# A change to a kernel

A Trainium2 kernel in raw Bass. Each change is traced through the code before it is run; then its result is given, and at the end why.

## The inputs

From the reference program:

~~~python
D_MODEL = 2048
BATCH = 1
SEQ = 256
DEPTH = 1
DEC_BATCH = 8
DEC_SEQ = 8
PAST_LEN = 256
PAGE_SIZE = 128
F32 = jnp.float32
N_META = 16
RMS_EPS = 1e-6
M_H = 4
M_DK = 128
M_DV = 256
M_CHUNK = 64
F_BIAS_INIT = 3.0
A_H = 8
A_DH = 128
IDX_H = 16
IDX_D = 64
TOPK_MAX = 256
Q_BLOCK = 128
REL_BUCKETS = 32
REL_MAX_DIST = 128
PEER_H = 8
PEER_DQ = 256
N_KEYS = 128
N_EXPERTS = N_KEYS * N_KEYS
PEER_TOPK = 16
PEER_BLOCK = 128
IN_SPLITS = (M_H * M_DK, M_H * M_DK, M_H * M_DV, M_H * M_DV, M_H, M_H,
             A_H * A_DH, A_H * A_DH, A_H * A_DH, IDX_H * IDX_D, IDX_D, IDX_H)
P_IN = sum(IN_SPLITS)
MIX = M_H * M_DV + A_H * A_DH
kernel_name = 'mlstm_dsa_peer_hybrid_step'
_drawn_inputs = setup_inputs
def setup_inputs(seed: int = 0) -> dict:
    key = jax.random.key(seed)
    ks = jax.random.split(key, 24)
    n_pages = PAST_LEN // PAGE_SIZE
    n_used = DEC_BATCH * n_pages
    n_pool = n_used + max(1, n_used // 4)
    def nrm(k, shape, s):
        return jax.random.normal(k, shape, F32) * s
    page_table = jax.random.permutation(ks[8], n_pool)[:n_used].reshape(DEC_BATCH, n_pages).astype(jnp.int32)
    return {
        'x_prompt': nrm(ks[0], (BATCH, SEQ, D_MODEL), 1.0),
        'x_sample': nrm(ks[1], (DEC_BATCH, DEC_SEQ, D_MODEL), 1.0),
        'cache_k': nrm(ks[2], (DEPTH, n_pool, PAGE_SIZE, A_H, A_DH), 1.0),
        'cache_v': nrm(ks[3], (DEPTH, n_pool, PAGE_SIZE, A_H, A_DH), 1.0),
        'cache_kidx': nrm(ks[4], (DEPTH, n_pool, PAGE_SIZE, IDX_D), 1.0),
        'state_C': nrm(ks[5], (DEPTH, DEC_BATCH, M_H, M_DK, M_DV), 0.1),
        'state_n': nrm(ks[6], (DEPTH, DEC_BATCH, M_H, M_DK), 0.1),
        'state_m': nrm(ks[7], (DEPTH, DEC_BATCH, M_H), 1.0),
        'page_table': page_table,
        'meta_tokens': nrm(ks[9], (N_META, D_MODEL), 1.0),
        'rel_bias': nrm(ks[10], (REL_BUCKETS, A_H), 0.5),
        'final_norm_g': 1.0 + nrm(ks[11], (D_MODEL,), 0.02),
        'norm1_g': 1.0 + nrm(ks[12], (DEPTH, D_MODEL), 0.02),
        'w_in': nrm(ks[13], (DEPTH, D_MODEL, P_IN), D_MODEL ** -0.5),
        'b_i': nrm(ks[14], (DEPTH, M_H), 0.1),
        'b_f': F_BIAS_INIT + nrm(ks[15], (DEPTH, M_H), 0.1),
        'mh_norm_g': 1.0 + nrm(ks[16], (DEPTH, M_H * M_DV), 0.02),
        'w_out': nrm(ks[17], (DEPTH, MIX, D_MODEL), MIX ** -0.5),
        'norm2_g': 1.0 + nrm(ks[18], (DEPTH, D_MODEL), 0.02),
        'peer_wq': nrm(ks[19], (DEPTH, D_MODEL, PEER_H * PEER_DQ), D_MODEL ** -0.5),
        'peer_k1': nrm(ks[20], (DEPTH, PEER_H, N_KEYS, PEER_DQ // 2), (PEER_DQ // 2) ** -0.5),
        'peer_k2': nrm(ks[21], (DEPTH, PEER_H, N_KEYS, PEER_DQ // 2), (PEER_DQ // 2) ** -0.5),
        'peer_u': nrm(ks[22], (DEPTH, N_EXPERTS, D_MODEL), D_MODEL ** -0.5),
        'peer_v': nrm(ks[23], (DEPTH, N_EXPERTS, D_MODEL), PEER_H ** -0.5),
    }
def setup_inputs(seed=0):
    import zlib
    import numpy as np
    out = dict(_drawn_inputs(seed))
    spreads = {}
    factors = {'final_norm_g': 8.423, 'b_f': 8.0, 'mh_norm_g': 3.107, 'norm2_g': 3.274}
    for name, (base, spread) in spreads.items():
        noise = np.random.default_rng([zlib.crc32(name.encode()), seed]).standard_normal(out[name].shape)
        drawn = base * np.exp(spread * noise) if base else spread * noise
        out[name] = __import__('jax').numpy.asarray(drawn.astype(out[name].dtype))
    for name, factor in factors.items():
        out[name] = (out[name] * factor).astype(out[name].dtype)
    return out
~~~

## The kernel

This version passes the check below. Parts that the changes do not touch are left out, as marked.

~~~python
from contextlib import ExitStack
import numpy as np
import concourse.bass as bass
from concourse import mybir
ALU = mybir.AluOpType
ACT = mybir.ActivationFunctionType
F32 = mybir.dt.float32
I32 = mybir.dt.int32
U32 = mybir.dt.uint32
FR = mybir.dt.float32r
AX_X = mybir.AxisListType.X
P = 128
D = 2048
KC = D // P
META, SEQ, SB, ST = 16, 256, 8, 8
TP = META + SEQ
TS = SB * ST
# ... lines 18 to 21 left out
IH, ID = 16, 64
# ... lines 23 to 25 left out
KS = PAST + ST
QW = AH * ST // 2
QG = AH // 2 * (QW + ST)
NK = 128
PH, PK = 8, 16
BUCKETS = 32
# ... lines 32 to 40 left out
SLOTS = [*range(J_IQ, J_IQ + 8), *range(J_IQ)]
IX_FIRST = 18
NO_META = {*range(J_MQ, J_MQ + 4), *range(J_MO, J_MO + 8), *range(J_AQ, J_AQ + 8), *range(J_IQ, J_IQ + 8)}
NAT = [(0, 128), (128, 128), (256, 16), (TP, TS)]
XTILES = [(0, 128), (128, 128), (256, 80)]
# ... lines 46 to 52 stand in the diff
POINTS_B = 2 * KC + 3 + 4 + 2 * KC + 1 + 8
LD = 256
SMALL_LOADS = 11
SM_W = (128, 80)
SM = 208
def bucket_of(rel):
    rel = np.maximum(rel, 0)
    half = BUCKETS // 2
    nf = np.maximum(rel, 1).astype(np.float32)
    scale = np.float32(np.log(128 / half))
    large = half + (np.log(nf / np.float32(half)).astype(np.float32) / scale * np.float32(BUCKETS - half)).astype(np.int32)
    return np.where(rel < half, rel, np.minimum(large, BUCKETS - 1))
# ... lines 65 to 88 left out
    at, packed, col = {}, [], 0
    for name, a in out.items():
        at[name] = (col, a.shape)
# ... lines 92 to 94 left out
def plan_jobs():
    jobs = []
    for i in range(3):
        jobs += [("x", i, q) for q in range(KC // 4)]
    early = [(key, n % 8) for n, key in enumerate(jobs)] + [(("gcols",), 4), (("bias", 0), 5), (("bias", 1), 6)] + [(("bt", h), 4 + h % 4) for h in range(AH)]
    early += [(("wcol",), 4)] + [(("ix", *divmod(k, IH)), 4 + (k + 1) % 4) for k in range(2 * IH)]
    jobs = [("natki",)]
    jobs += [("nat", i, q) for i in range(4) for q in range(7)]
    jobs += [("cols",), ("n0",), ("bs",)]
    for h in range(MH):
        jobs += [("mR", h)] + [("mS", h, j) for j in range(3)]
        jobs += [("sR", h), ("sW", h), ("sS", h)]
        jobs += [("mN", h, 0), ("mN", h, 1), ("mC", h), ("sN", h), ("mT", h, 0), ("mT", h, 1)]
        for b in range(SB):
            jobs += [("sC", h, b)]
        jobs += [("sT", h)]
    jobs += [("nout",)]
    for i in range(2):
        jobs += [("wrep",)] if i else []
        for h in range(AH + 3):
            jobs += [("aL", i, h)] if h < AH else []
            jobs += [("sI", h)] if h < SB and i else []
            jobs += [("aP", i, h - 2)] if 2 <= h < AH + 2 else []
            jobs += [("sScore",)] if h == AH and i else []
            jobs += [("aO", i, h - 3)] if h >= 3 else []
    jobs = early + [(key, n % 8) for n, key in enumerate(jobs)]
    lane = 0
    for q in range(SB + 2):
        for key, at_ in (("sL", q), ("sP", q - 1)):
            if 0 <= at_ < SB:
                jobs.append(((key, at_), lane % 6))
                lane += 1
    jobs.append((("sQ",), lane % 6))
    jobs += [(("sO",), 6), (("sT2",), 5)]
    query_jobs = lambda t: [(("qt", t, 0), 0), (("qt", t, 1), 1), (("pS", t, 0), 2), (("qt", t, 2), 3), (("pS", t, 1), 0),
# ... lines 130 to 137 stand in the diff
    for n, (key, b) in enumerate(jobs):
        order[key], home[key], turn[key] = n, b, used[b]
        used[b] += 1
    return order, home, turn
def build(nc, a, o, consts, const_at):
# ... lines 143 to 145 left out
    def at(name, offset, shape, dt=F32):
        return nc.alloc_sbuf_tensor_at(name, shape, dt, offset=base + offset, align_bytes=4)
# ... lines 148 to 150 left out
    ROUNDS = [PH * PK, PH * PK, PH * PK // 2]
    FIRST = [0, PH * PK, 2 * PH * PK]
    TOTAL = sum(ROUNDS)
    COLS = [P, P, TS]
    def tile_of(r):
        t = 0 if r < FIRST[1] else 1 if r < FIRST[2] else 2
# ... lines 157 to 175 stand in the diff
                k, f = row % KC, row // KC
                if r < NW:
                    full_read(sp, 2 * KC - 1)
                else:
                    last = r - NW
# ... lines 181 to 203 stand in the diff
            sp.dma_start(h1[2][TS * n:TS * n + TS, :], xs).then_inc(S["xr_in"], 16)
        broadcast(gf, a["final_norm_g"], "gf_in")
        weight_rows(a["w_out"][0], 2)
        weight_rows(a["peer_wq"][0], 3)
        for t in range(2):
            sp.wait_ge(S["y_done"], t + 1)
            out(yp[P * t:P * t + P], h1[t][:])
        for d in range(4):
            part = slice(512 * d, 512 * d + 512)
            sp.wait_ge(S["y_done"], 3 + d)
            out(ys[:, part], h1[2][0:TS, part])
    def tail_tensor(pe, open_bank, close, flip):
        def add_rows(r):
            t, j = tile_of(r)
            w = COLS[t]
            if j == 0:
                if t == 0:
                    banks_idle(pe, ("pS", 0, 3), range(4, 8))
                elif t == 1:
                    banks_idle(pe, ("pS", 2, 3), range(4))
                elif t == 2:
# ... lines 225 to 228 left out
            pe.wait_ge(row_in[r % NG], 16 * (r // NG + 1))
            for d in range(4):
                mm = pe.matmul(accs[t][d][0:w, :], diag[r % ND][:, 0:w], rows_in[r % NG][:, D + 512 * d:D + 512 * d + 512],
# ... lines 232 to 239 left out
        def query(t, q, what):
            b = open_bank((what, t, q))
            evacuated(pe, (("wq" if what == "qt" else "qt"), t, q))
            for n in range(4):
                part = slice((4 * q + n) * P, (4 * q + n + 1) * P)
                if what == "qt":
                    mm = flip(b[:, n * P:(n + 1) * P], qqn[t][:, part], P)
# ... lines 247 to 296 stand in the diff
                for k in range(KC):
                    r = 2 * KC * (part - 2) + KC * f + k
                    pe.wait_ge(wk_in[r % NW], 16 * (r // NW + 1))
                    for n in range(2):
                        for d in range(2):
                            mm = pe.matmul(outs[n][d][:], lhs[n][:, k, :], wk[r % NW][:, 512 * d:512 * d + 512], start=(k == 0), stop=(k == KC - 1))
                            if k == KC - 1:
                                close(mm)
                    if k < KC - 1:
                        mm.then_inc(S["wk_used"], 1)
                    beside()
        def project(g, beside):
# ... lines 309 to 311 left out
            product(2 * g, (mixB, mix2), beside)
            for _ in range(3):
                beside()
            for t in tiles:
                for q in range(4):
                    b = open_bank(("xt", t, q))
                    pe.wait_ge(S["x2n_done"], 4 * t + q + 1)
                    for n in range(4):
                        mm = flip(b[:, n * P:(n + 1) * P], x2n[t][:, (4 * q + n) * P:(4 * q + n + 1) * P], P)
                    close(mm)
# ... lines 322 to 330 stand in the diff
            beside()
            for t in tiles:
                for q, what in ((0, "qt"), (1, "qt"), (0, "pS"), (2, "qt"), (1, "pS"), (3, "qt"), (2, "pS"), (3, "pS")):
                    query(t, q, what)
                    if what == "pS":
                        beside()
        project(0, lambda: None)
        point, done = [0], [0]
        def beside():
            point[0] += 1
            while done[0] < rounds_by(point[0]) - 1:
                add_rows(done[0])
                done[0] += 1
        project(1, beside)
        while done[0] < TOTAL:
# ... lines 346 to 358 stand in the diff
            nc.scalar.activation(gate[t][:, h, :], gate[t][:, h, :], ACT.Exp, accum_out=gsum[t][:, h:h + 1]).then_inc(S["gate_exp"], 1)
        def row_squares(t):
            w = COLS[t]
            act.wait_ge(S["acc_done"], FIRST[t] + ROUNDS[t])
# ... lines 363 to 377 left out
        def evacuate(key, dst):
            b = take(act, key)
            give(nc.scalar.copy(dst, b[:] if len(dst.shape) == 2 else b[:].rearrange("p (n w) -> p n w", n=4)), key)
        def project(g, beside):
            tiles = ((0,), (1, 2))[g]
            def squares_of(t, d):
                evacuated(act, ("wo", t, d))
                part = slice(512 * d, 512 * d + 512)
                return nc.scalar.activation(x2n[t][:, part], h1[t][:, part], ACT.Square, accum_out=nst[t][:, d:d + 1])
            if g == 0:
                for n in range(3, KC):
                    weight_high(act, n)
# ... lines 390 to 392 left out
                for n in range(KC, KC + 2):
                    weight_high(act, n)
# ... lines 395 to 397 left out
            else:
                for f in range(2):
                    for _ in range(KC):
                        beside()
# ... lines 402 to 405 left out
            beside()
# ... lines 407 to 410 left out
            beside()
            beside()
            for t in tiles:
                for q in range(4):
                    if g:
                        evacuate(("xt", t, q), x2T[t][:, 4 * q:4 * q + 4, :])
                    else:
                        b = take(act, ("xt", 0, q))
                        nc.scalar.copy(lh[:, 4 * q:4 * q + 4, :], b[:].rearrange("p (n w) -> p n w", n=4)).then_inc(S["lhs_hi"], 1)
# ... lines 420 to 433 stand in the diff
                    for _ in range(KC):
                        beside()
                    if f == 0:
                        act.wait_ge(S["e_done"], PH)
                    for t in tiles:
                        for d in range(2 * f, 2 * f + 2):
                            evacuate(("wq", t, d), qqn[t][:, 512 * d:512 * d + 512])
            beside()
            for t in tiles:
                for q, what in ((0, "qt"), (1, "qt"), (0, "pS"), (2, "qt"), (1, "pS"), (3, "qt"), (2, "pS"), (3, "pS")):
                    evacuate((what, t, q), (x2T if what == "qt" else sc)[t][:, 4 * q:4 * q + 4, :])
                    if what == "pS":
                        beside()
# ... lines 447 to 449 left out
        gate_at = {HSTEPS * h - 1: (0, h) for h in range(1, PH)}
        for t in (1, 2):
            gate_at.update({POINTS_B + HSTEPS * (PH * (t - 1) + h) + 5: (t, h) for h in range(PH)})
        def beside():
            point[0] += 1
            while done[0] < min(rounds_by(point[0]), TOTAL):
                one_gelu(done[0])
                done[0] += 1
            if point[0] in gate_at:
                exp_gate(*gate_at[point[0]])
        project(1, beside)
        while done[0] < TOTAL:
            beside()
        nc.scalar.activation(nst[0][:, 6:7], ident[:, 0:1], ACT.Sqrt)
# ... lines 464 to 470 stand in the diff
            ids = expert2 if t == 2 else expert[t]
            for j in range(ROUNDS[t]):
# ... lines 473 to 478 stand in the diff
                                             in_offset=bass.IndirectOffsetOnAxis(ap=ids[:, j:j + 1], axis=0)).then_inc(row_in[r % NG], 16)
    def tail_vector(dve, link):
        rows3 = lambda v: v.rearrange("p (k a) -> p k a", a=1).to_broadcast([P, PK, PK])
        cols3 = lambda v: v.rearrange("p (a k) -> p a k", a=1).to_broadcast([P, PK, PK])
        def top_pair(tops, places, src):
            link(nc.vector.max(tops[:, 0:8], src))
            link(nc.vector.max_index(places[:, 0:8], tops[:, 0:8], src))
        def next_pair(tops, places, src):
            link(nc.vector.match_replace(src, tops[:, 0:8], src, GONE))
            link(nc.vector.max(tops[:, 8:16], src))
            link(nc.vector.max_index(places[:, 8:16], tops[:, 8:16], src))
        def key_of(n):
            link(nc.vector.tensor_tensor(equal[:], rows3(placef[:, n, :]), cols3(iota[:, 0:PK]), ALU.is_equal))
            link(nc.vector.tensor_tensor(equal[:], equal[:], cols3(bestf[:, n, :]), ALU.mult))
            link(nc.vector.tensor_reduce(slot[:, n, :], equal[:], AX_X, ALU.add))
        def head_step(t, h, u):
            if u < 2:
                if h % 2 == 0 and u == 0:
                    evacuated(dve, ("pS", t, h // 2))
                top_pair(best[:, u, :], besti[:, u, :], sc[t][:, 2 * h + u, :])
                next_pair(best[:, u, :], besti[:, u, :], sc[t][:, 2 * h + u, :])
            elif u == 2:
                link(nc.vector.tensor_tensor(cand[:].rearrange("p (k j) -> p k j", k=PK), rows3(best[:, 0, :]), cols3(best[:, 1, :]), ALU.add))
                link(nc.vector.tensor_copy(bestf[:], besti[:]))
                top_pair(sums, pair, cand[:])
            elif u == 3:
                next_pair(sums, pair, cand[:])
                nc.vector.tensor_tensor(gate[t][:, h, :], sums[:], sums[:, 0:1].to_broadcast([P, PK]), ALU.subtract).then_inc(S["best_done"], 1)
                link(nc.vector.tensor_scalar(place[:, 0, :], pair[:], 4, None, ALU.logical_shift_right))
                link(nc.vector.tensor_scalar(place[:, 1, :], pair[:], 15, None, ALU.bitwise_and))
                link(nc.vector.tensor_copy(placef[:], place[:]))
            elif u == 4:
                key_of(0)
# ... lines 512 to 520 stand in the diff
            for n in range(2):
                half = slice(TS * n, TS * n + TS)
                link(nc.vector.tensor_copy(gate2[half, :], flat[half, half]))
                ins = nc.vector.tensor_copy(expert2[half, :], expert[2][half, half])
            ins.then_inc(S["c_rows"], 1)
        def diagonal(r):
            t, j = tile_of(r)
            weight = gate[t][:].rearrange("p h k -> p (h k)") if t < 2 else gate2[:]
            src = ident if t < 2 else ident2[:]
            dve.wait_ge(S["gelu_done"], r + 1)
            if r >= ND:
                dve.wait_ge(S["acc_done"], r - ND + 1)
            nc.vector.tensor_scalar(diag[r % ND][:, 0:COLS[t]], src, dots[t % 2][:, j:j + 1], weight[:, j:j + 1], ALU.mult, ALU.mult).then_inc(S["diag_done"], 1)
        def row_mean(t):
# ... lines 535 to 537 left out
            nc.vector.tensor_scalar(ssq[0:w, 0:1], yst[0:w, 0:1], 1.0 / D, EPS, ALU.mult, ALU.add).then_inc(S["sums_ms"], 1)
        def row_out(t):
            w = COLS[t]
            dve.wait_ge(S["sums_rms"], t + 1)
            link(nc.vector.reciprocal(yst[0:w, 1:2], ssq[0:w, 0:1]))
            dve.wait_ge(S["gf_in"], 16)
            for d in range(4):
                part = slice(512 * d, 512 * d + 512)
                ins = nc.vector.scalar_tensor_tensor(h1[t][0:w, part], accs[t][d][0:w, :], yst[0:w, 1:2], gf[0:w, part], ALU.mult, ALU.mult)
                if t == 2 or d == 3:
                    ins.then_inc(S["y_done"], 1)
        def one_dot(r):
            t, j = tile_of(r)
            dve.wait_ge(row_in[r % NG], 16 * (r // NG + 1))
            u = rows_in[r % NG][:, 0:D]
            nc.vector.tensor_tensor_reduce(u, u, x2n[t][:], 1.0, 0.0, ALU.mult, ALU.add, dots[t % 2][:, j:j + 1]).then_inc(S["dot_done"], 1)
# ... lines 554 to 559 left out
        def project(g, beside):
            tiles = ((0,), (1, 2))[g]
            def add_input(t, d):
                part = slice(512 * d, 512 * d + 512)
                b = take(dve, ("wo", t, d))
                give(nc.vector.tensor_tensor(h1[t][:, part], h1[t][:, part], b[:], ALU.add), ("wo", t, d))
# ... lines 566 to 577 left out
            else:
                for f in range(2):
                    for _ in range(KC):
                        beside()
# ... lines 582 to 584 left out
            beside()
            dve.wait_ge(S["norm_sq"], g + 1)
            for t in tiles:
                link(nc.vector.tensor_reduce(nst[t][:, 5:6], nst[t][:, 0:4], AX_X, ALU.add))
                ins = nc.vector.tensor_scalar(nst[t][:, 4:5], nst[t][:, 5:6], 1.0 / D, EPS, ALU.mult, ALU.add)
            ins.then_inc(S["norm_ms"], 1)
            beside()
            dve.wait_ge(S["norm_rms"], g + 1)
            dve.wait_ge(S["g2_in"], 16)
            for t in tiles:
                link(nc.vector.reciprocal(nst[t][:, 5:6], nst[t][:, 4:5]))
                for q in range(4):
                    part = slice(512 * q, 512 * q + 512)
                    nc.vector.scalar_tensor_tensor(x2n[t][:, part], h1[t][:, part], nst[t][:, 5:6], g2[:, part], ALU.mult, ALU.mult).then_inc(S["x2n_done"], 1)
            if g == 0:
                for q in range(4):
                    b = take(dve, ("xt", 0, q))
                    dve.wait_ge(S["lhs_hi"], q + 2)
                    give(nc.vector.tensor_tensor(ll[:, 4 * q:4 * q + 4, :], b[:].rearrange("p (n w) -> p n w", n=4),
                                                 lh[:, 4 * q:4 * q + 4, :].bitcast(F32), ALU.subtract), ("xt", 0, q))
# ... lines 605 to 610 stand in the diff
        def samples_twice():
            evacuated(dve, ("sT2",))
            link(nc.vector.tensor_tensor(ident2[:], ident[:, 0:TS], ident[:, TS:P], ALU.add))
            for n in range(2):
                ins = nc.vector.tensor_copy(mix2[:, :, TS * n:TS * n + TS], mixC[:])
# ... lines 616 to 623 stand in the diff
            point[0] += 1
            last = min(rounds_by(point[0]), TOTAL)
            step = True
            while done[0] < last or step:
                r, done[0] = done[0], min(done[0] + 1, last)
                if r < last:
                    one_dot(r)
                if done[0] == last:
                    if left:
                        head_step(*left.pop(0))
                    step = False
                if r < last:
                    diagonal(r)
                    row_work(r)
        project(1, beside)
        for t in (1, 2):
            left += [(t, h, u) for h in range(PH) for u in range(HSTEPS)]
            while left:
                beside()
            if t == 2:
                halves()
        while done[0] < TOTAL:
            beside()
        row_mean(2)
        row_out(2)
    with ctx:
# ... lines 650 to 658 left out
        xnat = at("xnat", PR, [P, 3, D])
        WR = PR + NJ * CH
# ... lines 661 to 668 left out
        g1 = at("g1", 8192, [P, D])
        squares = at("squares", 16384, [P, D])
        grow = at("grow", 6016, [56, P])
        xnh = at("xnh", NR + 512, [P, KC, T], FR)
        xnl = at("xnl", WR + 33024, [P, KC, T], FR)
        wh = [at(f"wh{s}", NR + 22016 + 8192 * s, [P, KC, P], FR) for s in range(2)]
        wl = [at(f"wl{s}", WR + s * 16384, [P, KC, LD], FR) for s in range(2)]
# ... lines 676 to 743 left out
        kT = [at(f"kT{s}", o_, [P, AH, KS]) for s, o_ in enumerate((NR, 113408))]
        pz = at("pz", 92672, [P, 2, AH, 2 * TS - ST])
        vpage = [at(f"vpage{s}", o_, [P, 2, AH * DH]) for s, o_ in enumerate((PR, PR + 8192, SI))]
# ... lines 747 to 753 left out
        top8S = at("top8S", TS0 + 5408, [TS, 8])
        logitS = [at(f"logitS{s}", AV + 2304 + s * 1056, [AH * ST, KS]) for s in range(2)]
        stS = at("stS", AV + 4416, [AH * ST, 4])
        outS = at("outS", 8192, [P, AH * DH // 2])
        h1 = [at(f"h1_{n}", 8192 + 8192 * n, [P, D]) for n in range(3)]
# ... lines 759 to 769 stand in the diff
        pair = at("pair", TK + 64, [P, PK], U32)
        best = at("best", TK + 128, [P, 2, PK])
        besti = at("besti", TK + 256, [P, 2, PK], U32)
        bestf = at("bestf", TK + 384, [P, 2, PK])
        place = at("place", TK + 512, [P, 2, PK], U32)
# ... lines 775 to 778 left out
        gsum = [at(f"gsum{n}", TK + 2944 + 32 * n, [P, PH]) for n in range(3)]
# ... lines 780 to 783 left out
        gf = at("gf", WR + 33024, [P, D])
        mix2 = at("mix2", 128512, [P, KC, P])
        x2n = [at(f"x2n{n}", 154368 + 8192 * n, [P, D]) for n in range(3)]
        x2T = [at(f"x2T{n}", o_, [P, KC, P]) for n, o_ in enumerate((178944, WR + 33024 + 8192, 128512))]
        qqn = [at(f"qqn{n}", o_, [P, D]) for n, o_ in enumerate((187136, 178944, 187136))]
        sc = [at(f"sc{n}", o_, [P, 2 * PH, NK]) for n, o_ in enumerate((187136, 178944, 187136))]
        kT12 = at("kT12", 195328, [P, 2 * PH, NK])
        g2 = at("g2", 203520, [P, D])
        expert = [at(f"expert{n}", 2048 + 512 * n, [P, PH * PK], I32) for n in range(3)]
        gate = [at(f"gate{n}", 3584 + 512 * n, [P, PH, PK]) for n in range(3)]
        dots = [at(f"dots{n}", 5120 + 512 * n, [P, PH * PK]) for n in range(2)]
        expert2 = at("expert2", small, [P, PH * PK // 2], I32)
        gate2 = at("gate2", small + 256, [P, PH * PK // 2])
        bank = [ctx.enter_context(nc.psum_tensor(f"bank{i}", [P, 512], F32)) for i in range(8)]
        accs = [bank[4:8], bank[0:4], bank[4:8]]
        rb_dram = nc.dram_tensor("rb_dram", (AH, RW), F32).ap()
        bank_free = [sem(f"bank_free{i}") for i in range(8)]
        mm_ready = sem("mm_ready")
        S = {n: sem(n) for n in (
# ... lines 803 to 810 left out
            "best_done", "gate_exp", "e_done", "wk_used", "wk_hi", "wk_lo", "lhs_hi", "lhs_lo", "xr_in", "g2_in", "keys_in", "norm_sq", "norm_ms", "norm_rms",
# ... lines 812 to 814 left out
        row_in = [sem(f"row_in{n}") for n in range(NG)]
        wk_in = [sem(f"wk_in{n}") for n in range(NW)]
        wf_in = [sem(f"wf_in{n}") for n in range(NF)]
        def take(eng, key):
            eng.wait_ge(mm_ready, JOB[key] + 1)
            return bank[HOME[key]]
        def give(ins, key):
            return ins.then_inc(bank_free[HOME[key]], 1)
        def evacuated(eng, key):
            eng.wait_ge(bank_free[HOME[key]], TURN[key] + 1)
        def banks_idle(eng, key, which=range(8)):
            for b in which:
                n = sum(1 for k in JOB if HOME[k] == b and JOB[k] <= JOB[key])
                if n > 0:
                    eng.wait_ge(bank_free[b], n)
# ... lines 830 to 841 left out
        def _(sp):
            def out(dst, src):
                outs_sent[0] += 1
                sp.dma_start(dst, src).then_inc(S["out_sent"], 16)
            def load_block(b):
                if b >= 2:
                    sp.wait_ge(S["proj_mm"], 2 * (b - 1))
                if b == 0:
                    dst, src = wring[0][:, :, 0:SM], a["w_small"].rearrange("(k p) n -> p k n", p=P)
                else:
                    j = SLOTS[2 * (b - 1)]
                    col = C_MQ + P * j if j < J_AQ else C_AQ + P * (j - J_AQ)
                    dst, src = wring[b % 2][:], a["w_in"][0].rearrange("(k p) n -> p k n", p=P)[:, :, col:col + LD]
                sp.dma_start(dst, src).then_inc(S[f"w_in{b % 2}"], 16)
# ... lines 856 to 860 left out
            sp.dma_start(g1[:], bass.AP(tensor=g.tensor, offset=g.offset, ap=[[0, P], [1, D]])).then_inc(S["g1_in"], 16)
# ... lines 862 to 885 left out
            src = bass.AP(tensor=rb_dram.tensor, offset=rb_dram.offset, ap=[[1, P], [RW, AH], [1, BTW]])
            sp.dma_start(bt_raw[:], src).then_inc(S["bt_in"], 16)
            for h in range(AH):
                src = bass.AP(tensor=rb_dram.tensor, offset=rb_dram.offset + RW * h + 8, ap=[[1, ST], [1, KS]])
                sp.dma_start(bs_raw[ST * h:ST * h + ST], src).then_inc(S["bt_in"], 16)
# ... lines 891 to 905 left out
            for i, (_, w_) in enumerate(NAT):
                sp.dma_start(rows_out("kidx", i), nki[0:w_, i, :]).then_inc(S["ki_sent"], 16)
            for i, (_, w_) in enumerate(NAT):
# ... lines 909 to 971 left out
        def _(pe):
# ... lines 973 to 976 left out
            def close(mm):
                mm.then_inc(mm_ready, 1)
# ... lines 979 to 1002 left out
            for i, (_, w) in enumerate(XTILES):
# ... lines 1004 to 1038 left out
            for i, (c, w) in enumerate(NAT):
                mm = flip(b[0:w, ID * i:ID * i + ID], ikT[0:ID, c:c + w], ID)
            close(mm)
            for i, (c, w) in enumerate(NAT):
                for q, j in enumerate((J_MV, J_MV + 4, J_AV, J_AV + 4, J_AK, J_AK + 4, J_MK)):
# ... lines 1044 to 1047 left out
            b = open_bank(("cols",))
            pe.wait_ge(S["rows_done"], 1)
            pe.wait_ge(S["rows_exp"], 1)
            for j, (c, w) in enumerate(NAT):
                mm = flip(b[0:w, MH * j:MH * j + MH], crow[:, c:c + w], MH)
            for j, (c, w) in enumerate(NTILES):
# ... lines 1054 to 1190 left out
        def _(act):
            steps = [0]
            def link(ins):
                steps[0] += 1
                ins.then_inc(S["act_step"], 1)
                act.wait_ge(S["act_step"], steps[0])
# ... lines 1197 to 1202 left out
            def token_high(i):
                c, w = XTILES[i]
                for q in range(4):
                    b = take(act, ("x", i, q))
                    nc.scalar.copy(xnh[:, 4 * q:4 * q + 4, c:c + w], b[:, 0:4 * w].rearrange("p (n w) -> p n w", n=4)).then_inc(S["xnh_done"], 1)
            def high(n):
# ... lines 1209 to 1213 left out
                nc.scalar.copy(wh[n % 2][:, :, 0:w], wring[b % 2][:, :, P * (n % 2):P * (n % 2) + w]).then_inc(S["w_hi"], 1)
            def tile_out(n):
                act.wait_ge(S["proj_mm"], n + 1)
                t0 = tile_tokens(n)
                if n == 0:
                    ins = nc.scalar.copy(ikT[:], bank[0][:, 0:T])
                elif n == 1:
                    ins = nc.scalar.mul(iwT[:], bank[1][64:64 + IH, 0:T], scale_i)
                else:
                    ins = nc.scalar.copy(projT[:, SLOTS[n - 2], t0:T], bank[n % 4][:, t0:T])
# ... lines 1224 to 1238 left out
            for n in range(TILES + 2):
# ... lines 1240 to 1250 left out
                elif n == 9:
# ... lines 1252 to 1254 left out
                elif n == 38:
# ... lines 1256 to 1259 left out
            for i, (_, w) in enumerate(NAT):
                ins = nc.scalar.copy(nki[0:w, i, :], b[0:w, ID * i:ID * i + ID])
            give(ins, ("natki",))
            for i, (_, w) in enumerate(NAT):
                for q in (2, 3, 4, 5):
# ... lines 1265 to 1268 left out
                    give(nc.scalar.copy(dst, b[0:w, :]), ("nat", i, q))
# ... lines 1270 to 1280 left out
            for i in range(2):
                for h in range(AH + 3):
# ... lines 1283 to 1293 left out
                    if 2 <= h < AH + 2:
                        k = i * AH + h - 2
                        b = take(act, ("aP", i, h - 2))
                        nc.scalar.copy(probT[k % 2][:, 0:2, :], b[:, 0:2 * P].rearrange("p (n w) -> p n w", n=2))
                        give(nc.scalar.copy(probT[k % 2][0:META, 2, :], b[0:META, 2 * P:3 * P]), ("aP", i, h - 2))
                    if h >= 3:
                        b = take(act, ("aO", i, h - 3))
                        give(nc.scalar.copy(mix[i][:, AH + h - 3, :], b[:, 0:P]), ("aO", i, h - 3))
            act.wait_ge(S["pz_zero"], 1)
            act.wait_ge(S["m_sent"], 32)
            nc.scalar.copy(lh[:], mixA[:]).then_inc(S["lhs_hi"], 1)
            for q in range(SB + 1):
# ... lines 1306 to 1309 left out
                if q:
# ... lines 1311 to 1314 left out
                    give(nc.scalar.copy(pz[:, 0:2, :, TS - ST:TS], b[:, 0:2 * AH * ST].rearrange("p (n h t) -> p n h t", n=2, h=AH)), ("sP", n))
            for n in range(2):
                weight_high(act, n)
            b = take(act, ("sO",))
            give(nc.scalar.copy(outS[:], b[:]), ("sO",))
            weight_high(act, 2)
            b = take(act, ("sT2",))
            give(nc.scalar.copy(mixC[:, AH:2 * AH, :], b[:].rearrange("p (h t) -> p h t", h=AH)), ("sT2",))
            tail_scalar(act, link)
        @block.gpsimd
        def _(pool):
# ... lines 1326 to 1334 left out
            for n in range(2):
                rows_ = slice(ID * n, ID * n + ID)
                for c in range(IH // 2):
                    ins = nc.gpsimd.tensor_copy(iqz[rows_, :, (2 * c + n) * ST:(2 * c + n + 1) * ST],
                                                projT[rows_, J_IQ + c, TP:T].rearrange("p (b t) -> p b t", t=ST))
# ... lines 1340 to 1360 left out
        def _(dve):
            steps = [0]
            def link(ins):
                steps[0] += 1
                ins.then_inc(S["vec_step"], 1)
                dve.wait_ge(S["vec_step"], steps[0])
            def row_scale(i):
# ... lines 1368 to 1370 left out
                nc.vector.tensor_scalar(r, r, 1.0 / D, EPS, ALU.mult, ALU.add).then_inc(S["mean_done"], 1)
# ... lines 1372 to 1374 left out
                nc.vector.scalar_tensor_tensor(xnat[0:w, i, :], xnat[0:w, i, :], s, g1[0:w, :], ALU.mult, ALU.mult).then_inc(S["xn_done"], 1)
# ... lines 1376 to 1382 left out
            def low(n):
                w = tile_width(n)
                dve.wait_ge(S["w_hi"], n + 1)
                part = slice(P * (n % 2), P * (n % 2) + w)
                ring = n // 2 % 2
                nc.vector.tensor_tensor(wl[ring][:, :, part], wring[ring][:, :, part], wh[n % 2][:, :, 0:w].bitcast(F32), ALU.subtract).then_inc(S["w_lo"], 1)
# ... lines 1389 to 1487 left out
            def head_output(b, rows_, cells, e, turn, key, ht, squares_):
# ... lines 1489 to 1496 left out
                nc.vector.tensor_scalar(s2, s2, 1.0 / DV, EPS, ALU.mult, ALU.add).then_inc(S["ssq"], 1)
                dve.wait_ge(S["rms"], turn)
                link(nc.vector.reciprocal(s0, s2))
                nc.vector.tensor_scalar(ht[0:rows_, :], ht[0:rows_, :], s0, None, ALU.mult).then_inc(S["hn"], 1)
# ... lines 1501 to 1572 left out
            for i in range(2):
# ... lines 1574 to 1580 left out
                for h in range(AH + 1):
# ... lines 1582 to 1590 left out
                    if h:
# ... lines 1592 to 1594 left out
                        nc.vector.tensor_scalar(logit[k % 3][:], logit[k % 3][:], st[:, 4 + k % 2:5 + k % 2], None, ALU.mult).then_inc(S["prob_done"], 1)
# ... lines 1596 to 1609 left out
            for q in range(SB + 1):
                if q == 2:
                    dve.wait_ge(S["lhs_hi"], 1)
                    nc.vector.tensor_tensor(ll[:], mixA[:], lh[:].bitcast(F32), ALU.subtract).then_inc(S["lhs_lo"], 1)
# ... lines 1614 to 1620 left out
                if q:
# ... lines 1622 to 1625 left out
                    nc.vector.tensor_scalar(logitS[n % 2][:, 0:PAST], logitS[n % 2][:, 0:PAST], top8S[:, n % 2:n % 2 + 1], None, ALU.mult).then_inc(S["probS_done"], 1)
# ... lines 1627 to 1643 left out
def kernel(**inputs):
# ... lines 1645 to 1663 left out
    a["w_small"] = nc.dram_tensor("in_w_small", small.shape, F32, kind="ExternalInput").ap()
# ... lines 1665 to 1680 left out
~~~

## The check

Each version is built for the chip and then run in the instruction-level simulator with its race detector on. The run must end, and the outputs must be finite and agree with the reference within bounds. A version can fail by a data race, a semaphore race, a deadlock, NaN or inf, wrong values, a read of memory that it has not written, or a refusal by the build. The simulator fills memory that was never written with NaN and refuses most reads of bytes that still belong to an earlier tile. The race detector takes semaphore waits and drains, with what follows from them, as order. Queue order serves between TensorE's matmuls and transposes, except in the row-tile case below; on another engine it does not order a compute instruction's write after an earlier compute instruction's read, whatever the distance. It also counts as data races, when nothing orders them, two engines on one PSUM bank and 32-partition quadrant, reads included; two matmuls from different row tiles of one tiling mode into one bank and quadrant; and two Pool instructions in which different Q7 cores both read or both write the same 16 partitions, the cores being counted from each operand's start partition. A wait on an engine's compute instruction covers its earlier compute instructions. Most reads of SBUF or PSUM bytes last written under another tensor's name are refused, padding included.

## Change 1, to the kernel above

~~~diff
--- before.py
+++ after.py
@@ -46,7 +46,9 @@
 NTILES = [(0, 128), (128, 128), (256, 64)]
 BTW = 400
 RW = 528
-NG, ND, NW, NF, NH = 4, 4, 6, 6, 4
+NG, ND, NW, NF, NH = 4, 4, 6, 6, 3
+KU = 4
+FEW = KC + 8
 NQ = 3
 HD = 1024
 HSTEPS = 6
@@ -130,8 +132,8 @@
                             (("qt", t, 3), 1), (("pS", t, 2), 2), (("pS", t, 3), 3)]
     pair_jobs = lambda key: [((key, t, 2 * f + d), 2 * (t - 1) + d) for f in range(2) for t in (1, 2) for d in range(2)]
     jobs += [(("wo", 0, d), d) for d in range(4)] + [(("xt", 0, q), 4 + q) for q in range(4)]
-    jobs += [(("wq", 0, 0), 0), (("wq", 0, 1), 1), (("qt", 0, 0), 4), (("pS", 0, 0), 6), (("qt", 0, 1), 5), (("wq", 0, 2), 2), (("wq", 0, 3), 3),
-             (("pS", 0, 1), 7), (("qt", 0, 2), 0), (("qt", 0, 3), 1), (("pS", 0, 2), 2), (("pS", 0, 3), 3)]
+    for d, (qt_, ps_) in enumerate(((4, 6), (5, 7), (0, 2), (1, 3))):
+        jobs += [(("wq", 0, d), d), (("qt", 0, d), qt_), (("pS", 0, d), ps_)]
     jobs += pair_jobs("wo") + [(("xt", t, q), q) for t in (1, 2) for q in range(4)]
     jobs += pair_jobs("wq") + query_jobs(1) + query_jobs(2)
     order, home, turn, used = {}, {}, {}, [0] * 8
@@ -157,19 +159,35 @@
         return t, r - FIRST[t]
     def rounds_by(point):
         return min(point, POINTS_B) * 3 // 2 + max(0, point - POINTS_B)
+    def slot_of(n):
+        return n % NF if n < FEW else n % (NF // 2)
+    def slot_use(n):
+        return sum(1 for k in range(n) if slot_of(k) == slot_of(n))
     def full_read(eng, n):
-        part, k = n // KC, n % KC
-        if k == KC - 1:
-            take(eng, (("wo", "wq")[part], 0, 3))
+        if n == KC - 1:
+            take(eng, ("wo", 0, 3))
+        elif n < KC:
+            eng.wait_ge(S["wk_used"], n + 1)
+        elif n % KU == KU - 1:
+            take(eng, ("wq", 0, (n - KC) // KU))
         else:
-            eng.wait_ge(S["wk_used"], (KC - 1) * part + k + 1)
+            eng.wait_ge(S["wk_used"], KC - 1 + (n - KC) // KU * (KU - 1) + n % KU + 1)
+    FULL_USED = KC - 1 + KC // KU * (KU - 1)
     def tail_sync(sp, out):
-        def full_rows(w, part, rows_=range(KC)):
-            for k in rows_:
-                n = KC * part + k
-                if n >= NF:
-                    full_read(sp, n - NF)
-                sp.dma_start(wf[n % NF][:], w[P * k:P * k + P, :]).then_inc(wf_in[n % NF], 16)
+        def slot_ready(n):
+            before = [k for k in range(n) if slot_of(k) == slot_of(n)]
+            if before:
+                full_read(sp, before[-1])
+        def full_rows(rows_):
+            for n in rows_:
+                slot_ready(n)
+                sp.dma_start(wf[slot_of(n)][:], a["w_out"][0][P * n:P * n + P, :]).then_inc(wf_in[slot_of(n)], 16)
+        def column_blocks():
+            for n in range(KC, 2 * KC):
+                d, k = (n - KC) // KU, (n - KC) % KU
+                slot_ready(n)
+                src = a["peer_wq"][0][KU * P * k:KU * P * (k + 1), 512 * d:512 * d + 512].rearrange("(k p) c -> p k c", p=P)
+                sp.dma_start(wf[slot_of(n)][:].rearrange("p (k c) -> p k c", k=KU), src).then_inc(wf_in[slot_of(n)], 16)
         def weight_rows(w, part):
             for row in range(2 * KC):
                 r = 2 * KC * (part - 2) + row
@@ -181,23 +199,22 @@
                     if last % KC == KC - 1:
                         take(sp, (("wo", "wq")[last // (2 * KC)], 2, 2 * (last // KC % 2) + 1))
                     else:
-                        sp.wait_ge(S["wk_used"], 2 * (KC - 1) + last - last // KC + 1)
+                        sp.wait_ge(S["wk_used"], FULL_USED + last - last // KC + 1)
                 sp.dma_start(wk[r % NW][:], w[P * k:P * k + P, HD * f:HD * f + HD]).then_inc(wk_in[r % NW], 16)
         def broadcast(dst, src, done):
             sp.dma_start(dst[:], bass.AP(tensor=src.tensor, offset=src.offset, ap=[[0, P], [1, D]])).then_inc(S[done], 16)
         sp.wait_ge(S["iqz_done"], 1)
-        full_rows(a["w_out"][0], 0, range(3))
+        full_rows(range(3))
         xp, xs = a["x_prompt"][0], a["x_sample"].rearrange("b t d -> (b t) d")
         yp, ys = o["y_prompt"][0], o["y_sample"].rearrange("b t d -> (b t) d")
         take(sp, ("sP", SB - 1))
-        full_rows(a["w_out"][0], 0, range(3, KC // 2))
+        full_rows(range(3, KC // 2))
         evacuated(sp, ("sT2",))
         sp.dma_start(h1[0][:], xp[0:P]).then_inc(S["xr_in"], 16)
-        full_rows(a["w_out"][0], 0, range(KC // 2, KC))
+        full_rows(range(KC // 2, KC))
         broadcast(g2, a["norm2_g"][0], "g2_in")
-        full_rows(a["peer_wq"][0], 1, range(KC // 2))
         sp.dma_start(kT12[:], a["keys"].rearrange("d (n k) -> d n k", n=2 * PH)).then_inc(S["keys_in"], 16)
-        full_rows(a["peer_wq"][0], 1, range(KC // 2, KC))
+        column_blocks()
         take(sp, ("wq", 0, 3))
         sp.dma_start(h1[1][:], xp[P:2 * P]).then_inc(S["xr_in"], 16)
         for n in range(2):
@@ -247,50 +264,63 @@
                 else:
                     mm = pe.matmul(b[:, n * P:(n + 1) * P], x2T[t][:, 4 * q + n, :], kT12[:, 4 * q + n, :], start=True, stop=True)
             close(mm)
-        def first_query(k):
-            if k == KC - 4:
-                query(0, 0, "qt")
-            elif k == KC - 3:
-                pe.wait_ge(S["keys_in"], 16)
-                query(0, 0, "pS")
-            elif k == KC - 2:
-                query(0, 1, "qt")
+        def first_queries(outs):
+            def unit(n):
+                d, first = (n - KC) // KU, (n - KC) % KU * KU
+                pe.wait_ge(S["wk_lo"], n + 1)
+                for i in range(KU):
+                    k = first + i
+                    if d == 0:
+                        evacuated(pe, ("xt", 0, k // 4))
+                    cols = slice(512 * i, 512 * i + 512)
+                    pe.matmul(outs[d][:], lh[:, k, :], wfh[n % NH][:, cols], start=(k == 0), stop=False)
+                    pe.matmul(outs[d][:], ll[:, k, :], wfh[n % NH][:, cols], start=False, stop=False)
+                    mm = pe.matmul(outs[d][:], lh[:, k, :], wfl[slot_of(n)][:, cols], start=False, stop=(k == KC - 1))
+                if k == KC - 1:
+                    close(mm)
+                else:
+                    mm.then_inc(S["wk_used"], 1)
+            for d in range(4):
+                n = KC + KU * d
+                unit(n)
+                if d:
+                    query(0, d - 1, "qt")
+                unit(n + 1)
+                if d == 1:
+                    pe.wait_ge(S["keys_in"], 16)
+                if d:
+                    query(0, d - 1, "pS")
+                for k in range(2, KU):
+                    unit(n + k)
+            query(0, 3, "qt")
+            query(0, 3, "pS")
         def product(part, lhs, beside):
             key = ("wo", "wq")[part % 2]
             if part < 2:
                 outs = [open_bank((key, 0, d)) for d in range(4)]
-                if part == 0:
-                    pe.wait_ge(S["lhs_lo"], 1)
+                if part:
+                    first_queries(outs)
+                    return
+                pe.wait_ge(S["lhs_lo"], 1)
                 def cell(k, d):
-                    n = KC * part + k
-                    pe.wait_ge(S["wk_lo"], n + 1)
+                    pe.wait_ge(S["wk_lo"], k + 1)
                     cols = slice(512 * d, 512 * d + 512)
-                    pe.matmul(outs[d][:], lh[:, k, :], wfh[n % NH][:, cols], start=(k == 0), stop=False)
-                    pe.matmul(outs[d][:], ll[:, k, :], wfh[n % NH][:, cols], start=False, stop=False)
-                    mm = pe.matmul(outs[d][:], lh[:, k, :], wfl[n % NF][:, cols], start=False, stop=(k == KC - 1))
+                    pe.matmul(outs[d][:], lh[:, k, :], wfh[k % NH][:, cols], start=(k == 0), stop=False)
+                    pe.matmul(outs[d][:], ll[:, k, :], wfh[k % NH][:, cols], start=False, stop=False)
+                    mm = pe.matmul(outs[d][:], lh[:, k, :], wfl[slot_of(k)][:, cols], start=False, stop=(k == KC - 1))
                     if k == KC - 1:
                         close(mm)
                     elif d == 3:
                         mm.then_inc(S["wk_used"], 1)
                 for k in range(KC - 4):
-                    if part and k % 4 == 0:
-                        evacuated(pe, ("xt", 0, k // 4))
                     for d in range(4):
                         cell(k, d)
-                    if k == 0 and part == 0:
+                    if k == 0:
                         sample_turn()
-                if part:
-                    evacuated(pe, ("xt", 0, 3))
-                for d in range(2):
-                    for k in range(KC - 4, KC - 1):
-                        cell(k, d)
-                for d in range(2):
-                    cell(KC - 1, d)
-                for k in range(KC - 4, KC):
-                    for d in (2, 3):
-                        cell(k, d)
-                    if part and k < KC - 1:
-                        beside(k)
+                for half in ((0, 1), (2, 3)):
+                    for k in range(KC - 4, KC):
+                        for d in half:
+                            cell(k, d)
                 return
             for f in range(2):
                 outs = [[open_bank((key, t, 2 * f + d)) for d in range(2)] for t in (1, 2)]
@@ -322,9 +352,7 @@
                     if q % 2:
                         beside()
             if g == 0:
-                product(1, (), first_query)
-                for q, what in ((1, "pS"), (2, "qt"), (3, "qt"), (2, "pS"), (3, "pS")):
-                    query(0, q, what)
+                product(1, (), beside)
                 return
             evacuated(pe, ("xt", tiles[-1], 3))
             product(2 * g + 1, [x2T[t] for t in tiles], beside)
@@ -346,13 +374,13 @@
             add_rows(done[0])
             done[0] += 1
     def weight_high(act, n):
-        act.wait_ge(wf_in[n % NF], 16 * (n // NF + 1))
+        act.wait_ge(wf_in[slot_of(n)], 16 * (slot_use(n) + 1))
         if n >= NH:
             full_read(act, n - NH)
-        nc.scalar.copy(wfh[n % NH][:], wf[n % NF][:]).then_inc(S["wk_hi"], 1)
+        nc.scalar.copy(wfh[n % NH][:], wf[slot_of(n)][:]).then_inc(S["wk_hi"], 1)
     def weight_low(dve, n):
         dve.wait_ge(S["wk_hi"], n + 1)
-        nc.vector.tensor_tensor(wfl[n % NF][:], wf[n % NF][:], wfh[n % NH][:].bitcast(F32), ALU.subtract).then_inc(S["wk_lo"], 1)
+        nc.vector.tensor_tensor(wfl[slot_of(n)][:], wf[slot_of(n)][:], wfh[n % NH][:].bitcast(F32), ALU.subtract).then_inc(S["wk_lo"], 1)
     def tail_scalar(act, link):
         def exp_gate(t, h):
             act.wait_ge(S["best_done"], PH * t + h + 1)
@@ -420,14 +448,19 @@
                     if q % 2:
                         beside()
             if g == 0:
-                for n in range(KC + 2, 2 * KC):
+                for n in range(KC + 2, KC + 6):
                     weight_high(act, n)
-                for q, what in ((0, "wq"), (1, "wq"), (0, "qt"), (0, "pS"), (1, "qt"), (2, "wq"), (3, "wq"),
-                                (1, "pS"), (2, "qt"), (3, "qt"), (2, "pS"), (3, "pS")):
-                    if what == "wq":
-                        evacuate((what, 0, q), qqn[0][:, 512 * q:512 * q + 512])
-                    else:
-                        evacuate((what, 0, q), (x2T if what == "qt" else sc)[0][:, 4 * q:4 * q + 4, :])
+                for d in range(4):
+                    evacuate(("wq", 0, d), qqn[0][:, 512 * d:512 * d + 512])
+                    later = range(KC + KU * d + 6, min(KC + KU * d + 10, 2 * KC))
+                    for n in later[0:1]:
+                        weight_high(act, n)
+                    evacuate(("qt", 0, d), x2T[0][:, 4 * d:4 * d + 4, :])
+                    for n in later[1:2]:
+                        weight_high(act, n)
+                    evacuate(("pS", 0, d), sc[0][:, 4 * d:4 * d + 4, :])
+                    for n in later[2:]:
+                        weight_high(act, n)
                 return
             else:
                 for f in range(2):
@@ -464,7 +497,6 @@
         row_squares(2)
         row_root(2)
     def tail_pool(pool):
-        take(pool, ("wq", 0, 3))
         for t in range(3):
             if t == 2:
                 pool.wait_ge(S["c_rows"], 1)
@@ -473,6 +505,8 @@
                 r = FIRST[t] + j
                 if t < 2 and j % PK == 0:
                     pool.wait_ge(S["e_done"], PH * t + j // PK + 1)
+                if r == NG // 2:
+                    full_read(pool, FEW - 1)
                 if r >= NG:
                     pool.wait_ge(S["acc_done"], r - NG + 1)
                 nc.gpsimd.indirect_dma_start(out=rows_in[r % NG][:], out_offset=None, in_=UV_DR,
@@ -512,9 +546,12 @@
             else:
                 key_of(1)
                 nc.vector.scalar_tensor_tensor(expert[t][:, PK * h:PK * h + PK], slot[:, 0, :], float(NK), slot[:, 1, :], ALU.mult, ALU.add).then_inc(S["e_done"], 1)
-                dve.wait_ge(S["gate_exp"], PH * t + h + 1)
-                link(nc.vector.reciprocal(gsum[t][:, h:h + 1], gsum[t][:, h:h + 1]))
-                link(nc.vector.tensor_scalar(gate[t][:, h, :], gate[t][:, h, :], gsum[t][:, h:h + 1], None, ALU.mult))
+                if t or h:
+                    gate_share(t, h)
+        def gate_share(t, h):
+            dve.wait_ge(S["gate_exp"], PH * t + h + 1)
+            link(nc.vector.reciprocal(gsum[t][:, h:h + 1], gsum[t][:, h:h + 1]))
+            link(nc.vector.tensor_scalar(gate[t][:, h, :], gate[t][:, h, :], gsum[t][:, h:h + 1], None, ALU.mult))
         def halves():
             dve.wait_ge(S["e_done"], PH * 3)
             flat = gate[2][:].rearrange("p h k -> p (h k)")
@@ -605,6 +642,8 @@
                     weight_low(dve, KC + 1 + q)
                 for n in range(KC + 5, 2 * KC):
                     weight_low(dve, n)
+                    for u in range(HSTEPS)[2 * (n - KC - 7):2 * (n - KC - 6)] if n >= KC + 7 else ():
+                        head_step(0, 0, u)
             beside()
             for _ in range(2 * len(tiles) + 2 * KC + 1 + 4 * len(tiles)):
                 beside()
@@ -616,8 +655,7 @@
             ins.then_inc(S["mix_dup"], 1)
         project(0, lambda: None)
         dve.wait_ge(S["x2n_done"], 4)
-        for u in range(HSTEPS):
-            head_step(0, 0, u)
+        gate_share(0, 0)
         point, done = [0], [0]
         left = [(0, h, u) for h in range(1, PH) for u in range(HSTEPS)]
         def beside():
@@ -759,11 +797,11 @@
         rows_in = [at(f"rows_in{n}", 32768 + 16384 * n, [P, 2 * D]) for n in range(NG)]
         diag = [at(f"diag{n}", 98304 + 512 * n, [P, P]) for n in range(ND)]
         wk = [at(f"wk{n}", 100352 + 4096 * n, [P, HD]) for n in range(NW)]
-        full_at = [100352 + 8192 * n for n in range(3)] + [62464 + 8192 * n for n in range(3)]
+        full_at = [100352 + 8192 * n for n in range(3)] + [65536 + 8192 * n for n in range(3)]
         wf = [at(f"wf{n}", o_, [P, D]) for n, o_ in enumerate(full_at)]
         wfl = [at(f"wfl{n}", o_, [P, D], FR) for n, o_ in enumerate(full_at)]
-        wfh = [at(f"wfh{n}", o_, [P, D], FR) for n, o_ in enumerate((46080, 54272, 29696, 37888))]
-        lh = at("lh", 16640, [P, KC, P], FR)
+        wfh = [at(f"wfh{n}", o_, [P, D], FR) for n, o_ in enumerate((24576, 162560, 137984))]
+        lh = at("lh", 16384, [P, KC, P], FR)
         ll = at("ll", 176384, [P, KC, P], FR)
         TK = 124928
         sums = at("sums", TK, [P, PK])
~~~

### Trace

1. Hunks in order.
   - Constants: NH 4→3; new KU=4, FEW=24.
   - plan_jobs: wq/qt/pS of tile 0 interleaved per d, on banks 0-3, (4,5,0,1) and (6,7,2,3).
   - slot_of, slot_use, full_read, FULL_USED: the wf ring and the wk_used counts.
   - tail_sync: peer_wq now arrives as column blocks; the FULL_USED offset moves; the keys load goes ahead of the blocks.
   - tail_tensor: first_query becomes first_queries, with units of four k for one d and queries between them; product(part 0) is reduced to w_out.
   - project: call with part 1 simplified.
   - weight_high/weight_low: index through slot_of.
   - tail_scalar: the order of copies and evacuations.
   - tail_pool: the wait on wq(0,3) goes; full_read(FEW-1) is placed before r=2.
   - tail_vector: gate_share split off; head_step(0,0,u) moves into the low loop.
   - Addresses: wf/wfl 3-5 to 65536..90112; wfh to 24576, 162560, 137984; lh to 16384. ll and x2T stay.

2. Job order. mm_ready increments must follow JOB order. PE closes wq(0,0) at unit 19, then runs unit(20), query qt(0,0), unit(21), query pS(0,0), units 22 and 23 with close wq(0,1). The plan says wq0, qt0, pS0, wq1, and so on to qt3, pS3. They agree. For qt(0,2) on bank 0, the earlier turn is wq(0,0), which ScalarE evacuates before PE reaches d=3. This closes.

3. wk_used counts. Part 0 gives 15 increments (k=0..14, at d==3), and k=15 closes. In part 1, units 16, 17, 18 increment and 19 closes. full_read(16) waits for 15+0+0+1=16; full_read(20) waits for 15+3+0+1=19; full_read(30) waits for 15+9+2+1=27. FULL_USED = 15+12 = 27, which agrees. full_read(19) is `take(eng, ("wq", 0, 0))`, full_read(31) takes wq(0,3).

4. Ring slots. For n=0..23 the slot is n%6: 18→0, 23→5. For n=24..31 it is n%3: 24→0, 25→1, 26→2, 27→0, 31→1. slot_use(24) counts 0, 6, 12, 18 = 4, so the wait is 80; slot_use(27)=5, so 96. Both match the number of loads into that slot. slot_ready(24) waits on the full read of 18, slot_ready(27) on that of 24. wf slot bytes are rewritten as wfl by VectorE in place, and PE's read of wfl comes after wk_lo. Closed.

5. Does the early gather hit a weight buffer? rows_in[0] and [1] take 32768..65536. The new wfh buffers lie at 24576..32768, 137984..146176 and 162560..170752, and wf 3-5 start at 65536. Rounds 0 and 1 touch none of these. Rounds 2 and 3 take 65536..98304, behind `full_read(pool, FEW - 1)`: n=23 is the last user of slots 3-5, and 23 % 4 == 3 means take wq(0,1), after units 21-23. This closes for the weights. Earlier tenants of 32768..65536 are partly in left-out lines, but the first gather waits e_done, which follows pS(0,0).

6. wfh placement. wfh0 24576..32768 is h1_2; xs is loaded there after `take(sp, ("wq", 0, 3))`, the last unit. wfh1 is x2n1, written in project(1). lh 16384..24576 is h1_1, loaded behind the same take. Tenants of 137984 before the tail are in left-out lines. NH=3: weight_high(n) waits full_read(n-3), which is the last reader of that slot.

7. DVE and ScalarE progress. After weight_low(23), head_step(0,0,0) and (0,0,1) wait for `("pS", 0, 0)`. PE needs wk_lo 22 for unit 21 before it, already produced. ScalarE evacuates wq(0,0), copies 22, evacuates qt(0,0), copies 23, evacuates pS(0,0). Copy 22 waits full_read(19), copy 23 waits full_read(20); PE gives both without later copies. No cycle appears here.

8. Where do the interleaved query results go? ScalarE: `evacuate(("qt", 0, d), x2T[0][:, 4 * d:4 * d + 4, :])`. x2T0 is at 178944, 8192 bytes. ll is at 176384, 8192 bytes, so 176384..184576. Both use the same `at`, with the same base. They overlap over 178944..184576. ll[:, k] sits at 176384+512k, so x2T0[:, 0:4] = 178944..180992 is ll[:, 5..8]; x2T0[:, 4:8] is ll[:, 9..12]; x2T0[:, 8:12] includes ll[:, 13..15].

9. Did the old order keep this apart? There query(0,0,"qt") came after cell(12, 3), when every d had finished k≤11, so ll 5..8 were dead. query(0,1,"qt") came at k=14, when 9..12 were dead. query(0,2,"qt") came after the product. So the sharing was safe only because k was outermost near the end.

10. New order. The first query qt(0,0) is issued after unit(20), with d=1 and k=0..3. Next comes unit(21): (21-16)%4 = 1, so first=4 and k=4..7, and it executes `pe.matmul(outs[d][:], ll[:, k, :], ...)` for k=5,6,7, reading 178944..180480. ScalarE's write to those bytes waits through `take(act, ("qt", 0, 0))` on mm_ready, met by the close of the query before unit 21.

11. Could another wait on ScalarE cover unit 21? Between evacuating wq(0,0) and qt(0,0) it runs weight_high(22) alone: wf_in of slot 4, and full_read(19), the close of wq(0,0). Neither mentions unit 21, whose increment raises wk_used to full_read(21). On the other side, PE waits for the qt evacuation only inside query pS, `evacuated(pe, (("wq" if what == "qt" else "qt"), t, q))`, after unit 21. wk_lo 22 for unit 21 comes from VectorE low(21), which follows ScalarE's high(21), issued before the evacuation. Nothing orders the ScalarE write and the PE reads in either direction. The Trainium skill says engines run in parallel and synchronize only through semaphores, and that unsynchronized access to one memory is a hazard.

12. Later consequences. After pS(0,0) PE is ordered behind the write; unit 22 (k=8..11) reads ll[:, 8], now query data. Every d=2 and d=3 unit with k=5..8 reads x2T bytes under the name ll. That would be a refused read or wrong values, but only after unit 21.

13. Weighing. Counts, slots, banks and the gather close in the printed lines. The fault is the evacuation into x2T0 over live ll. The earliest pair is ScalarE's qt(0,0) copy against unit 21's ll reads, unordered on every schedule, so a data race is forecast first. The stale-name read of unit 22 onward, also certain, ranks second because it comes later.

Verdict before the run: it fails with a data race (chance of passing: 3 in 100).

### Result

The version deadlocked.

~~~text
DeadlockException: Deadlock detected!
simulate(): machine quiescent with 48 timeline(s) still parked — deadlock:
  core 0 I-12210: parked on SemWait { wait: SyncWait { sync_type: semaphore, id: 188, ant_name: Some("wk_hi"), wait_mode: sem_ge_imm, wait_value: Some(16), wait_reg: None }, receive_overhead_ns: 7 }
  core 0 I-5256: parked on SemWait { wait: SyncWait { sync_type: semaphore, id: 189, ant_name: Some("wk_lo"), wait_mode: sem_ge_imm, wait_value: Some(16), wait_reg: None }, receive_overhead_ns: 29 }
~~~

## Trying a fix

One instruction waits for `wk_hi` 16, as `weight_low(15)` does; another waits for `wk_lo` 16, as `cell(15, 0)` does. Missing is `weight_high(15)`. With `NH` cut from 4 to 3 it waits on `full_read(12)`, `wk_used` 13, raised by `cell(12, 3)`. But the closing loop still runs k=12..15 for d=0 and 1 before any d=2 or 3, so `cell(15, 0)` precedes `cell(12, 3)`: a cycle. The split tail may span only `NH` rows; this keeps the three buffers.

Steps 8 to 12 hold as a second, later fault. x2T0 needs bytes outside ll. Those of qqn0 and sc0 serve: within each quarter, the query is flipped out before x2T0 overwrites it, and sc0 follows the product.

~~~diff
--- before.py
+++ after.py
@@ -313,5 +313,5 @@
                     elif d == 3:
                         mm.then_inc(S["wk_used"], 1)
-                for k in range(KC - 4):
+                for k in range(KC - NH):
                     for d in range(4):
                         cell(k, d)
@@ -319,5 +319,5 @@
                         sample_turn()
                 for half in ((0, 1), (2, 3)):
-                    for k in range(KC - 4, KC):
+                    for k in range(KC - NH, KC):
                         for d in half:
                             cell(k, d)
@@ -823,5 +823,5 @@
         mix2 = at("mix2", 128512, [P, KC, P])
         x2n = [at(f"x2n{n}", 154368 + 8192 * n, [P, D]) for n in range(3)]
-        x2T = [at(f"x2T{n}", o_, [P, KC, P]) for n, o_ in enumerate((178944, WR + 33024 + 8192, 128512))]
+        x2T = [at(f"x2T{n}", o_, [P, KC, P]) for n, o_ in enumerate((187136, WR + 33024 + 8192, 128512))]
         qqn = [at(f"qqn{n}", o_, [P, D]) for n, o_ in enumerate((187136, 178944, 187136))]
         sc = [at(f"sc{n}", o_, [P, 2 * PH, NK]) for n, o_ in enumerate((187136, 178944, 187136))]
~~~

`cell(12, 3)` now precedes every cell of k=13..15, so `weight_high(15)` gets its buffer; closes stay in d order and `wk_used` still gains 15. For x2T0, `take` of qt orders each overwrite after PE's reads of that qqn0 quarter, and `take` of pS orders sc0 after the product, with no new bytes claimed. The remaining risk is an earlier tenant, in left-out lines, under the moved wfh, wf or lh buffers, or under the earlier head steps' scratch. Chance of passing: 70 in 100.

The patched version passed the check.

The run confirms that the patched version ends with good outputs; it was not run on a chip. The deadlock is cured without undoing the three buffers. Given up is one row of the split tail: six cells, not eight, now follow the closes of d=0 and 1. Moving `x2T0` was never tested alone, so the run does not prove that the overlap with `ll` would have failed. The earlier tenants of the moved buffers stand partly in left-out lines, so for them only the run speaks.

## Why change 1 failed

The deciding rule comes from the code: the closing loop leaves four rows of the first product open at once, so their high copies need four buffers, or the loop must open no more rows than there are buffers.

Before the change `NH` was 4, and copy 15 waited only for k = 11, whose `cell(11, 3)` PE runs before the closing loop.

A chip would hang too: the Trainium skill's page on debugging hangs names an unsatisfiable set of semaphore waits as a cause.

The trace in hindsight. Step 6 stopped short at "NH=3: weight_high(n) waits full_read(n-3), which is the last reader of that slot". The sentence is true, but it shows only that the wait protects the slot, not that PE reaches that read before it needs copy n. Step 3 counted 15 increments "at d==3" without placing them in PE's order. Step 7 looked for a cycle only around units 20 to 23, in the second product.

Step 13 wrongly called the slots closed, though the counts are right, and wrongly forecast the data race as the first failure: PE never gets past the first product, so unit 21 never runs.

The overlap in steps 8 to 12 is real by the addresses, but it lies after the deadlock and no run reached it. The patched version lacks it: `x2T0` at 187136 starts beyond the end of `ll` at 184576.

To carry over. When a change shrinks a ring of buffers, set the slot's reuse wait against the consumer's loop order: if the consumer must open more entries than the ring has slots before it finishes the first of them, the ring deadlocks, even though each wait names the right last reader.
